# A change to a kernel

A Trainium2 kernel in raw Bass. Each change is traced through the code before it is run; then its result is given, and at the end why.

## The inputs

From the reference program:

~~~python
D_MODEL = 1024
BATCH = 1
SEQ = 512
DEPTH = 2
EPS = 1e-6
MLSTM_HEADS = 4
MLSTM_HEAD_DIM = 128
MLSTM_WIDTH = MLSTM_HEADS * MLSTM_HEAD_DIM
MLSTM_CHUNK = 128
CONV_GROUPS = 4
CONV_CH = D_MODEL // 2
CONV_K = 3
IN0_WIDTH = 4 * MLSTM_WIDTH + 2 * MLSTM_HEADS + 3 * CONV_CH
MIX0_WIDTH = MLSTM_WIDTH + CONV_CH
SB_HEADS = 16
SB_HEAD_DIM = D_MODEL // SB_HEADS
SB_BLOCK = 128
PEER_HEADS = 8
PEER_NKEYS = 128
PEER_EXPERTS = PEER_NKEYS * PEER_NKEYS
PEER_QDIM = 256
PEER_HALF = PEER_QDIM // 2
PEER_TOPK = 16
PEER_TOKEN_BLOCK = 128
kernel_name = "hybrid_mlstm_conv_stickbreak_peer"
_drawn_inputs = setup_inputs
def setup_inputs(seed: int = 0) -> dict:
    key = jax.random.key(seed)
    ks = iter(jax.random.split(key, 40))
    nrm = lambda shape, s: jax.random.normal(next(ks), shape, jnp.float32) * s
    gain = lambda n: 1.0 + 0.02 * jax.random.normal(next(ks), (n,), jnp.float32)
    D = D_MODEL
    inp = {}
    inp["x"] = nrm((BATCH, SEQ, D), 1.0)
    inp["c"] = nrm((BATCH, D), 1.0)
    inp["l0_ada_w"] = nrm((D, 6 * D), 0.2 * D ** -0.5)
    inp["l0_ada_b"] = nrm((6 * D,), 0.01)
    inp["l0_norm_mix"] = gain(D)
    inp["l0_w_in"] = nrm((D, IN0_WIDTH), D ** -0.5)
    inp["l0_b_igate"] = nrm((MLSTM_HEADS,), 0.5)
    inp["l0_b_fgate"] = jnp.linspace(3.0, 6.0, MLSTM_HEADS, dtype=jnp.float32) + nrm((MLSTM_HEADS,), 0.1)
    inp["l0_conv_w"] = nrm((CONV_K, CONV_CH), CONV_K ** -0.5)
    inp["l0_mlstm_norm"] = gain(MLSTM_WIDTH)
    inp["l0_w_out"] = nrm((MIX0_WIDTH, D), MIX0_WIDTH ** -0.5)
    inp["l0_norm_ffn"] = gain(D)
    inp["l0_peer_wq"] = nrm((D, PEER_HEADS * PEER_QDIM), D ** -0.5)
    inp["l0_peer_k1"] = nrm((PEER_NKEYS, PEER_HALF), PEER_HALF ** -0.5)
    inp["l0_peer_k2"] = nrm((PEER_NKEYS, PEER_HALF), PEER_HALF ** -0.5)
    inp["l0_peer_u"] = nrm((PEER_EXPERTS, D), D ** -0.5)
    inp["l0_peer_v"] = nrm((PEER_EXPERTS, D), PEER_HEADS ** -0.5)
    inp["l1_ada_w"] = nrm((D, 6 * D), 0.2 * D ** -0.5)
    inp["l1_ada_b"] = nrm((6 * D,), 0.01)
    inp["l1_norm_mix"] = gain(D)
    inp["l1_w_qkv"] = nrm((D, 3 * D), D ** -0.5)
    inp["l1_q_norm"] = gain(SB_HEAD_DIM)
    inp["l1_k_norm"] = gain(SB_HEAD_DIM)
    inp["l1_w_out"] = nrm((D, D), D ** -0.5)
    inp["l1_norm_ffn"] = gain(D)
    inp["l1_peer_wq"] = nrm((D, PEER_HEADS * PEER_QDIM), D ** -0.5)
    inp["l1_peer_k1"] = nrm((PEER_NKEYS, PEER_HALF), PEER_HALF ** -0.5)
    inp["l1_peer_k2"] = nrm((PEER_NKEYS, PEER_HALF), PEER_HALF ** -0.5)
    inp["l1_peer_u"] = nrm((PEER_EXPERTS, D), D ** -0.5)
    inp["l1_peer_v"] = nrm((PEER_EXPERTS, D), PEER_HEADS ** -0.5)
    return inp
def setup_inputs(seed=0):
    import zlib
    import numpy as np
    out = dict(_drawn_inputs(seed))
    spreads = {}
    factors = {'l0_b_igate': 43.312,
     'l0_mlstm_norm': 2.868,
     'l1_ada_b': 2.75,
     'l1_norm_mix': 3.281,
     'l1_q_norm': 6.577,
     'l1_k_norm': 6.454,
     'l1_norm_ffn': 10.156}
    for name, (base, spread) in spreads.items():
        noise = np.random.default_rng([zlib.crc32(name.encode()), seed]).standard_normal(out[name].shape)
        drawn = base * np.exp(spread * noise) if base else spread * noise
        out[name] = __import__('jax').numpy.asarray(drawn.astype(out[name].dtype))
    for name, factor in factors.items():
        out[name] = (out[name] * factor).astype(out[name].dtype)
    return out
~~~

## The kernel

This version passes the check below. Parts that the changes do not touch are left out, as marked.

~~~python
from contextlib import ExitStack
import concourse.bass as bass
from concourse import mybir
F32 = mybir.dt.float32
F32R = mybir.dt.float32r
BF16 = mybir.dt.bfloat16
U32 = mybir.dt.uint32
ALU = mybir.AluOpType
ACT = mybir.ActivationFunctionType
AX_X = mybir.AxisListType.X
ds = bass.ds
P = 128
SEQ = 512
D = 1024
DC = D // P
# ... lines 16 to 65 left out
assert Z_AT < Z_HALF
# ... lines 67 to 75 left out
N_OUT = DC
N_WQ = 2 * PH
N_DENSE = 2 * NKEYS
N_QKV = 3 * DC
IN0 = 0
OUT0 = IN0 + N_IN
WQ0 = OUT0 + N_OUT
DENSE0 = WQ0 + N_WQ
QKV1 = DENSE0 + N_DENSE
OUT1 = QKV1 + N_QKV
WQ1 = OUT1 + N_OUT
DENSE1 = WQ1 + N_WQ
N_TILES = DENSE1 + N_DENSE
WQ = (WQ0, WQ1)
DENSE = (DENSE0, DENSE1)
OUTP = (OUT0, OUT1)
RING = 4
LEAD = 3
ADA = 6 * DC
def evacuators():
    dense = "a" * NKEYS + "n" * (NKEYS - DC) + "d" * DC
    layer = "d" * N_OUT + "a" * N_WQ + dense
    return "a" * N_IN + layer + "a" * N_QKV + layer
COUNTS = {"scores": N_WQ, "sc": N_WQ, "ranked": N_WQ, "gate_arg": 1, "gate_exp": 1, "ex": 3, "ex_tp": 3,
          "exT": 5, "hot": QUADS, "one": QUADS, "one_lo": QUADS, "gate_lo": 1, "g_mm": PAIRS_OF_TOKENS, "g_hi": PAIRS_OF_TOKENS, "g_out": PAIRS_OF_TOKENS, "stored0": 16 * PIECES * ((STORED + 1) // 2), "stored1": 16 * PIECES * (STORED // 2), "picked": 2,
          "h_rows": 1, "u_row": 16 * PICKS // U_ROWS, "v_row": 16 * PICKS // V_ROWS, "dotted": PICKS, "z_gel": 2,
          "added": PICKS, "acc": DENSE_C - 1, "y_rows": 2 * DENSE_C, "turned": DC,
          "gel_stored": 16 * (NKEYS // 4 - 1), "unit0": 16 * NKEYS // UNIT - 16, "unit1": 16 * NKEYS // UNIT, "product": NKEYS, "a_hi": NKEYS,
          "acted": NKEYS}
NORMS = ("n0", "f0", "n1", "f1")
HALVED = ("f0", "f1")
HALF = SEQ // 2
HALF_CH = CH // 2
NORM_COUNTS = {"sq": DC, "acc": DC, "var": 1, "std": 1, "root": 1, "rstd": 1, "y": DC, "hi": DC, "lo": DC}
BY_VECTOR = {"n0": 0, "n1": DC // 2}
SHIFT = {"n0": (0, 0), "f0": (0, 3 * DC), "n1": (1, 0), "f1": (1, 3 * DC)}
def counted(layer):
    return {name: n * layer for name, n in COUNTS.items()}
def normed(tag, name):
    def count(t):
        if t in HALVED:
            return DC + 2 if name in ("sq", "acc") else 2 * NORM_COUNTS[name]
        return NORM_COUNTS[name]
    return sum(count(t) for t in NORMS[:NORMS.index(tag)])
LOW_ROW = 32
KEY_AT = [sum(SEQ - n * P for n in range(j + 1, CH)) for j in range(CH)]
KEPT_KEYS = sum(SEQ - n * P for n in range(CH))
# ... lines 123 to 138 stand in the diff
DOTS_AHEAD = 3
LATE_ROWS = 4
EVAC = evacuators()
assert len(EVAC) == N_TILES
def emptied(kind, t):
    return EVAC[:t + 1].count(kind)
def build(nc, stream, x_t, c, ada, ada_b, gains, gate_b, conv_w, mnorm, keys, qk_norm, u0, v0, u1, v1, out_t):
    ctx = ExitStack()
    base = -(-nc.sbuf_base // 64) * 64
    limit = nc.sbuf_usable_end
    place = [base]
    def sb(name, shape, dt=F32):
        size = mybir.dt.size(dt)
        for n in shape[1:]:
            size *= n
        t = nc.alloc_sbuf_tensor_at(name, shape, dt, offset=place[0])
        place[0] += -(-size // 64) * 64
        assert place[0] <= limit, (name, place[0], limit)
        return t
    ident = sb("ident", [P, P])
    identb = sb("identb", [P, P], BF16)
    ones = sb("ones", [P, P])
    mean = sb("mean", [P, 1])
    root_mean = sb("root_mean", [P, CH])
    halfones = sb("halfones", [P, P])
    negtri = sb("negtri", [P, P])
    masked = sb("masked", [P, P], BF16)
    causal = sb("causal", [P, P])
    rowsel_at = place[0]
    rowsel = sb("rowsel", [LOW_ROW + HEADS, HEADS, P], F32R)
    iota = sb("iota", [P, P])
    mod = sb("mod", [P, 2, ADA])
    adab = sb("adab", [P, 2, ADA])
    gain = sb("gain", [P, 4, DC])
    scol = sb("scol", [P, 4, DC])
    g1p = sb("g1p", [P, 4, DC])
    gateb = sb("gateb", [HEADS, 2])
    convw = sb("convw", [P, HEADS, 3])
    mnormc = sb("mnormc", [P, HEADS])
    qkn = sb("qkn", [P, 2])
    keysT = sb("keysT", [P, 2, 2, NKEYS])
    cvec = sb("cvec", [P, D])
    adacol = sb("adacol", [P, 2])
    gain_b = sb("gain_b", [P, DC])
    grant = sb("grant", [P, 1])
# ... lines 184 to 204 left out
    assert place[0] <= limit
# ... lines 206 to 228 left out
    assert place[0] <= arena + 82 * KB
# ... lines 230 to 241 left out
    assert place[0] <= temp_at + 3 * HEADS * SEQ * 4
# ... lines 243 to 252 left out
    assert place[0] <= arena + 64 * KB
# ... lines 254 to 259 left out
    assert place[0] >= arena + 80 * KB
# ... lines 261 to 271 left out
    ada_out = sb("ada_out", [P, ADA_SPARE, D])
    place[0] = arena + 64 * KB
    ada_mid = sb("ada_mid", [P, ADA_SPARE, D])
# ... lines 275 to 296 left out
    assert place[0] <= limit - 4 * SEQ * 4
# ... lines 298 to 309 left out
    assert place[0] <= limit - 4 * DENSE_T * 4 - (limit % 64)
# ... lines 311 to 323 left out
    assert place[0] <= ranked_end
# ... lines 325 to 344 left out
    def S(name):
        if name not in sems:
            sems[name] = ctx.enter_context(nc.semaphore(name))
        return sems[name]
# ... lines 349 to 366 left out
    def _(sp_):
        def load(i, s):
            sp_.dma_start(raw[:, s, :], stream[ds(i * RING + s, 1), :, :].rearrange("a p n -> p (a n)")
                          ).then_inc(landed[s], 16)
        def load_x(q):
            rows = slice(2 * q, 2 * q + 2)
            sp_.dma_start(xT[:, rows, :], x_t[:, rows, :]).then_inc(S(f"x_landed{q}"), 16)
        def load_first_ada(k):
            sp_.dma_start(ada_first[:, k, :, :], ada[0:2 * DC].rearrange("(s k) p n -> k p s n", s=2)[k]
                          ).then_inc(S(f"ada_part{k}"), 16)
        sp_.dma_start(cvec[:], c.partition_broadcast(P)).then_inc(S("c_landed"), 16)
        load_first_ada(0)
        load_x(0)
        load_x(1)
        load_first_ada(1)
        load_x(2)
        load_x(3)
        load(0, 0)
        load(0, 1)
        load_first_ada(2)
        load(0, 2)
        load(0, 3)
        for k in range(3, DC):
            load_first_ada(k)
        def load_after(t, off=0):
            sp_.wait_ge(split_lo, t - RING + 1 + off)
            sp_.dma_start(raw[:, t % RING, :], stream[ds(t + off, 1), :, :].rearrange("a p n -> p (a n)")
                          ).then_inc(landed[t % RING], 16)
        def loads(first, end):
            rounds = (end - first) // RING
            if rounds:
                with sp_.Fori(0, rounds) as i:
                    for t in range(first, first + RING):
                        load_after(t, i * RING)
            for t in range(first + rounds * RING, end):
                load_after(t)
        def load_unit(layer, u):
            past = counted(layer)
            if u >= 2:
                sp_.wait_ge(S("acted"), past["acted"] + UNIT * (u - 1))
            own = ds((u * UNIT - KEPT) % NKEYS, UNIT)
            sp_.dma_start(gates[:, u % 2, :, :, :], g_dram[layer].rearrange("b p e t -> p b e t")[
                :, :, own, :]).then_inc(S(f"unit{u % 2}"), 16)
            if u * UNIT >= KEPT:
                if u == 2:
                    for s in range(4):
                        sp_.wait_ge(S(f"gel_stored{s}"), past["gel_stored"] + 16 * (NKEYS // 4 - 1))
                sp_.dma_start(gin[:, u % 2, :, :], gel_dram[layer].rearrange("e p t -> p e t")[
                    :, own, :]).then_inc(S(f"unit{u % 2}"), 16)
        def stack_head(h):
            m, own = h // 2, slice(HD * (h % 2), HD * (h % 2) + HD)
# ... lines 418 to 424 stand in the diff
                for half, x in enumerate(pair):
                    rows = slice(HD * half, HD * half + HD)
                    sp_.dma_start(stacks[h % 2][rows, n, :].bitcast(F32), x[own, :].bitcast(F32)
                                  ).then_inc(S(f"stacked{h % 2}"), 16)
        done = RING
        for layer in range(2):
            past, v0_ = counted(layer), DENSE[layer] + NKEYS
            if layer:
                for h in range(2):
                    loads(done, QKV1 + STACK_FROM[h])
                    stack_head(h)
                    done = QKV1 + STACK_FROM[h]
                loads(done, OUT1 + LEAD + RING)
                for h in range(2, SB_HEADS):
                    stack_head(h)
                done = OUT1 + LEAD + RING
            loads(done, DENSE[layer] + FIRST_UNIT_AT + UNIT_LEAD)
            for s in range(2):
                sp_.wait_ge(S(f"stored{s}"), past[f"stored{s}"] + 16 * PIECES * ((STORED + 1 - s) // 2))
            for s in range(4):
                sp_.wait_ge(S(f"gel_stored{s}"), past["gel_stored"] + 16 * (2 * UNIT // 4))
            for u in range(2):
                load_unit(layer, u)
            for t in range(DENSE[layer] + FIRST_UNIT_AT + UNIT_LEAD, v0_ + NKEYS):
                u, r = divmod(t - v0_ + 1, UNIT)
                if r == 0 and 2 <= u < NKEYS // UNIT:
                    load_unit(layer, u)
                load_after(t)
            done = v0_ + NKEYS
        sp_.wait_ge(S("out_stored"), 16 * DC)
    @block.gpsimd
    def _(pool):
        def link(ins, n=[0]):
            n[0] += 1
            ins.then_inc(S("pool_link"), 1)
            pool.wait_ge(S("pool_link"), n[0])
        for dst, src in ((adab, ada_b), (gain, gains), (gateb, gate_b), (convw, conv_w), (mnormc, mnorm),
                         (keysT, keys), (qkn, qk_norm)):
            pool.dma_start(dst[:], src).then_inc(S("small_landed"), 16)
        pool.memset(mean[:], 1.0 / D).then_inc(S("mean_ready"), 1)
        pool.memset(eps[:], EPS)
        for t, v in ((ident, 0.0), (identb, 0.0), (ones, 1.0), (halfones, 1.0), (negtri, -1.0),
                     (masked, MASKED), (causal, 1.0)):
            pool.memset(t[:], v)
# ... lines 469 to 473 left out
        link(pool.affine_select(out=sel, in_=sel, compare_op=ALU.not_equal, fill=1.0, base=0,
                                pattern=[[-1, HEADS], [0, P]], channel_multiplier=1))
# ... lines 476 to 565 left out
    def _(act):
# ... lines 567 to 573 left out
        def link(ins, n=[0]):
            n[0] += 1
            ins.then_inc(S("act_link"), 1)
            act.wait_ge(S("act_link"), n[0])
# ... lines 578 to 581 left out
        def ada_load(n):
            b = n % 4
            wait(act, S("ada_used"), n - 3)
            act.dma_start((ada_w, ada_more)[b // 2][:, b % 2, :], ada[2 * DC + n]).then_inc(S(f"ada{b}"), 16)
        def v_ada_load(i):
            act.wait_ge(S("ada_used"), 4 * DC + V_COL + max(i - 1, 0))
            act.dma_start(ada_w[:, i % 2, :], ada[6 * DC + V_COL + i]).then_inc(S(f"ada{i % 2}"), 16)
        def spare_load(tile, col, first, i):
            if i >= ADA_SPARE:
                act.wait_ge(S("ada_used"), 4 * DC + col + i - ADA_SPARE + 1)
            b = (first + i) % ADA_SPARE
            act.dma_start(tile[:, b, :], ada[6 * DC + col + i]).then_inc(S(f"ada_part{b}"), 16)
# ... lines 594 to 605 left out
        def norm(tag):
# ... lines 607 to 609 left out
            for k in range(DC):
                act.wait_ge(S("norm_y"), normed(tag, "y") + k + 1)
                act.activation(h_hi[:, k, :], hw[:, k, :], ACT.Identity, bias=mod[:, l, part + k:part + k + 1]
# ... lines 613 to 635 left out
        def head_work(h, step, beside=None):
# ... lines 637 to 642 left out
            elif step == 2:
# ... lines 644 to 651 left out
            elif step == 3:
# ... lines 653 to 657 left out
        for m in range(N_IN):
# ... lines 659 to 671 left out
            elif which == 0:
                act.activation(qT[:, k, :], b[:], ACT.Copy, scale=float(P) ** -0.5).then_inc(e, 1)
            elif which == 6:
# ... lines 675 to 692 left out
                ada_load(2 * (m - ADA_FROM) + 5)
            if HEADS_FROM <= m < N_IN - 1:
                head_work(*divmod(m - HEADS_FROM, 4), beside=t + 1 + LEAD if m == N_IN - 2 else None)
        def mixed(h):
            act.wait_ge(S("mix"), h + 1)
            act.activation(h_hi[:, h, :], qT[:, h, :], ACT.Copy).then_inc(S("mix_hi"), 1)
        for k in range(1, HEADS):
            conv_high(k)
        high(OUT0 + LEAD)
        for h in range(HEADS - 1):
            mixed(h)
        head_work(HEADS - 1, 3)
        mixed(HEADS - 1)
        def half_square(layer, m, half):
            own, tag = slice(half * HALF, half * HALF + HALF), f"f{layer}"
            if half == 0:
                act.wait_ge(S("x_half"), 2 * layer + m - DC + 3)
            else:
                act.wait_ge(emptied_sem["d"], emptied("d", OUTP[layer] + m))
            act.wait_ge(S("norm_acc"), normed(tag, "acc") + m - 1)
            act.activation(sq[:, m % 2, own], xT[:, m, own], ACT.Square).then_inc(S("norm_sq"), 1)
        def half_root(layer, half):
            own, tag = slice(half * HALF_CH, half * HALF_CH + HALF_CH), f"f{layer}"
            act.wait_ge(S("norm_var"), normed(tag, "var") + half + 1)
            act.activation(root_mean[:, own], root_mean[:, own], ACT.Sqrt).then_inc(S("norm_std"), 1)
        def half_highs(layer, half):
            own, tag = slice(half * HALF, half * HALF + HALF), f"f{layer}"
            l, part = SHIFT[tag]
            for k in range(DC):
                act.wait_ge(S("norm_y"), normed(tag, "y") + half * DC + k + 1)
                act.activation(h_hi[:, k, own], hw[:, k, own], ACT.Identity, bias=mod[:, l, part + k:part + k + 1]
                               ).then_inc(S("norm_hi"), 1)
        def projected_out(layer):
            for m in range(N_OUT):
                t = OUTP[layer] + m
                if m == N_OUT - 2:
                    high(t + LEAD)
                    half_square(layer, m, 0)
                    half_square(layer, m + 1, 0)
                    half_square(layer, m, 1)
                    half_root(layer, 0)
                    high(t + 1 + LEAD)
                    half_square(layer, m + 1, 1)
                    break
# ... lines 737 to 749 stand in the diff
            half_root(layer, 1)
            half_highs(layer, 1)
            def scores_out(m):
                act.wait_ge(S("scores"), past["scores"] + m + 1)
                act.activation(sc[:, m, :, :], misc[m % 2][:].rearrange("p (c n) -> p c n", c=CH),
                               ACT.Copy).then_inc(S("sc"), 1)
            for m in range(N_WQ):
                t = WQ[layer] + m
                high(t + LEAD)
                act.wait_ge(tile_done, t + 1)
                wait(act, S("scores"), past["scores"] + m - 1)
                act.activation(qs[:, m % 2, :], bank[t % RING][:], ACT.Copy
                               ).then_inc(emptied_sem["a"], 1)
                if m:
                    scores_out(m - 1)
            scores_out(N_WQ - 1)
            t0 = DENSE[layer]
            stored = [S(f"gel_stored{s}") for s in range(4)]
            def u_tile(n, off=0, pairs=()):
                t, s = t0 + n, n % 4
                high(t + LEAD, off)
                for p in pairs:
                    gates_high(p)
                act.wait_ge(tile_done, t + 1 + off)
                wait(act, stored[s], past["gel_stored"] + 16 * (n // 4) + off * 4)
                act.activation(gel[:, s, :], bank[t % 2][:, 0:DENSE_T], ACT.Gelu).then_inc(emptied_sem["a"], 1)
                if n < NKEYS - KEPT:
                    act.wait_ge(emptied_sem["a"], emptied("a", t) + off)
                    act.dma_start(gel_dram[layer][ds(n + off, 1)].rearrange("a p t -> p (a t)"), gel[:, s, :]
                                  ).then_inc(stored[s], 16)
                for p in pairs:
                    if p % 2 and p // 2 + 2 < QUADS:
                        low_planes(p // 2 + 2)
            for n in range(4):
                u_tile(n)
            first = 16
            with act.Fori(0, (first - 4) // 4) as i:
                for n in range(4, 8):
                    u_tile(n, i * 4)
            for n in range(first, first + 4):
                u_tile(n)
            act.wait_ge(S("gate_arg"), past["gate_arg"] + 1)
            act.activation(ex[:, 2, :, :], ex[:, 2, :, :], ACT.Exp).then_inc(S("gate_exp"), 1)
            for n in range(first + 4, U_EARLY):
# ... lines 794 to 842 left out
            for v in range(NKEYS):
# ... lines 844 to 851 left out
                if layer == 0 and v % 7 == 0 and v // 7 < V_DOTS:
# ... lines 853 to 865 left out
        peer(0)
        norm("n1")
        act.preload_act_table_set("natural_log_exp_and_others")
        act.activation(negtri_r[:], negtri[:], ACT.Copy)
        act.activation(negones_r[:], ones[:], ACT.Copy, scale=-1.0).then_inc(S("neg"), 1)
        act.activation(half_r[:], halfones[:], ACT.Copy).then_inc(S("half_r"), 1)
        def root(m):
            act.wait_ge(S("qk_ss"), m + 1)
            act.activation(qrs[:], misc[2 + m % 2][:], ACT.Ln, bias=eps[:], scale=1.0 / HD).then_inc(S("qk_ln"), 1)
            act.wait_ge(S("qk_ln"), m + 1)
            act.activation(qrs[:], qrs[:], ACT.Exp, scale=-0.5).then_inc(S("qk_rstd"), 1)
        def v_out(k):
            act.wait_ge(S("av_tp"), k + 1)
            act.activation(av[:, :, k * P:(k + 1) * P], misc[0][:].rearrange("p (c n) -> p c n", c=CH),
                           ACT.Copy).then_inc(S("av_out"), 1)
        def sticks(h, groups):
            for g in groups:
                own = GROUP_KEYS[g]
                act.wait_ge(S("z_abs"), GROUPS * h + g + 1)
                zs = sp[:, h % 2, own]
                act.activation(zs, zs, ACT.Exp, scale=-1.0).then_inc(S("z_exp"), 1)
                act.wait_ge(S("z_exp"), GROUPS * h + g + 1)
                act.activation(zs, zs, ACT.Ln, bias=1.0).then_inc(S("z_ln"), 1)
        for m in range(N_QKV):
            t = QKV1 + m
            high(t + LEAD)
            if m == HEAD_AT[0] + 1:
                sticks(0, range(GROUPS))
            if m == HEAD_AT[1] + 1:
                sticks(1, range(GROUPS - 1))
            act.wait_ge(tile_done, t + 1)
            if m < 2 * DC:
                wait(act, S("qk_done"), m - 1)
                act.activation(qsq[:, m % 2, :], bank[t % RING][:], ACT.Square)
                act.activation(qsq_hi[:, m % 2, :], bank[t % RING][:], ACT.Square)
                act.activation(qf[:, m % 2, :], bank[t % RING][:], ACT.Copy
                               ).then_inc(emptied_sem["a"], 1)
            else:
                if m < 2 * DC + 2:
                    act.wait_ge(S("qk_done"), m - 1)
                wait(act, S("av_tp"), m - 2 * DC - 1)
                act.activation(qf[:, m % 2, :], bank[t % RING][:], ACT.Copy
                               ).then_inc(emptied_sem["a"], 1)
            if 1 <= m <= 2 * DC:
# ... lines 910 to 917 stand in the diff
            wait(act, S("att_out"), h - 1)
            for g, own in enumerate(GROUP_KEYS):
                act.wait_ge(S("logw"), GROUPS * h + g + 1)
                act.activation(att[:, h % 2, own], zgroup(h, g), ACT.Exp).then_inc(S("att"), 1)
        def mixed(h):
            o = HD * (h % 2)
            act.wait_ge(S("att_out"), h + 1)
            act.activation(h_hi[o:o + HD, h // 2, :], obank(h)[o:o + HD, :], ACT.Copy
                           ).then_inc(S("o_hi"), 1)
        for h in range(SB_HEADS):
            if h >= 2:
                sticks(h, range(GROUPS))
            if h >= 1:
                weights(h - 1)
            if h >= 2:
                mixed(h - 2)
        weights(SB_HEADS - 1)
        mixed(SB_HEADS - 2)
        mixed(SB_HEADS - 1)
        projected_out(1)
        peer(1)
        for m in range(DC):
            act.wait_ge(emptied_sem["d"], emptied("d", N_TILES - 1) - DC + m + 1)
            act.dma_start(out_t[:, m, :], xT[:, m, :]).then_inc(S("out_stored"), 16)
    @block.tensor
    def _(pe):
        def tile(t, hi, lo, off=0, ready=None, width=SEQ, more=None):
            b = bank[t % RING]
            pe.wait_ge(split_lo, t + 1 + off)
            if t >= RING:
                k = EVAC[t - RING]
                pe.wait_ge(emptied_sem[k], emptied(k, t - RING) + off)
            for k in range(DC):
                if ready:
                    ready(k)
                wh = w_hi[:, t % RING, k * P:(k + 1) * P]
                wl = w_lo[:, t % RING, k * P:(k + 1) * P]
                out = b[:, 0:width]
                pe.matmul(out, wh, hi(k), start=(k == 0), stop=False)
                pe.matmul(out, wh, lo(k), start=False, stop=False)
                mm = pe.matmul(out, wl, hi(k), start=False, stop=(k == DC - 1))
            if more:
                mm = more(b)
            mm.then_inc(tile_done, 1)
# ... lines 962 to 1041 left out
        def ends_and_first(layer):
            tag, ends, t0 = f"f{layer}", OUTP[layer] + N_OUT - 2, WQ[layer]
# ... lines 1044 to 1134 left out
        def head_work(h, step):
# ... lines 1136 to 1149 left out
            elif step == 1:
# ... lines 1151 to 1160 left out
            elif step == 2:
# ... lines 1162 to 1194 left out
        for m in range(N_IN):
            if m == 0:
                in_tiles()
            elif m >= RING:
# ... lines 1199 to 1245 left out
        for m in range(OUT_FIRST, N_OUT - 2):
            h_tile(OUT0 + m)
        def peer(layer):
# ... lines 1249 to 1256 left out
            for m in range(N_WQ):
                if m == 0:
                    ends_and_first(layer)
                elif m >= 2:
# ... lines 1261 to 1326 left out
        def logits(h, blocks=(3, 2, 1, 0)):
            q, k_hi, k_lo_ = (stacks[h % 2][:, n, :] for n in range(3))
            pe.wait_ge(S(f"stacked{h % 2}"), STACKED * (h // 2 + 1))
            for j in blocks:
# ... lines 1331 to 1340 left out
                elif j < 2:
                    pe.matmul(zq(h, j, j)[:, 0:P], identb[:], masked[:], start=False, stop=True,
                              skip_group_check=True).then_inc(S("z"), 1)
        for m in range(N_QKV):
            if m == 0:
                first_tiles("n1", QKV1)
            elif m >= 2:
# ... lines 1348 to 1398 left out
        for m in range(N_OUT - 2):
# ... lines 1400 to 1402 left out
    def _(dve):
        links = [0]
        def link(ins):
            links[0] += 1
            ins.then_inc(S("dve_link"), 1)
            dve.wait_ge(S("dve_link"), links[0])
        def ada_dot(row, dst):
            dve.tensor_tensor_reduce(row, row, cvec[:], 1.0, 0.0, ALU.mult, ALU.add, dst).then_inc(S("ada_used"), 1)
        def v_mod_dot(i):
            dve.wait_ge(S(f"ada{i % 2}"), 16 * (DC + i // 2 + 1))
            ada_dot(ada_w[:, i % 2, :], mod[:, 1, V_COL + i:V_COL + i + 1])
        def spare_dot(tile, col, r):
            b = r % ADA_SPARE
            dve.wait_ge(S(f"ada_part{b}"), 16 * (r // ADA_SPARE + 2))
            dve.tensor_tensor_reduce(tile[:, b, :], tile[:, b, :], cvec[:], 1.0, 0.0, ALU.mult, ALU.add,
                                     mod[:, 1, col:col + 1]).then_inc(S("ada_used"), 1)
        def biased(first, end):
            return dve.tensor_tensor(mod[:, 1, first:end], mod[:, 1, first:end], adab[:, 1, first:end], ALU.add)
        def columns(n, l, part):
            return dve.scalar_tensor_tensor(out=scol[:, n, :], in0=mod[:, l, part + DC:part + 2 * DC], scalar=1.0,
                                     in1=gain[:, n, :], op0=ALU.add, op1=ALU.mult)
# ... lines 1424 to 1444 left out
        def norm(tag, n):
# ... lines 1446 to 1449 left out
            for k in range(DC):
                dve.wait_ge(S("norm_y"), normed(tag, "y") + k + 1)
                dve.wait_ge(S("norm_hi"), normed(tag, "hi") + k + 1)
                dve.scalar_tensor_tensor(out=h_lo[:, k, :], in0=hw[:, k, :], scalar=mod[:, l, part + k:part + k + 1],
                                         in1=h_hi[:, k, :].bitcast(F32), op0=ALU.add, op1=ALU.subtract
                                         ).then_inc(S("norm_lo"), 1)
        def x_update(t, m, n, off=0, width=SEQ):
# ... lines 1457 to 1460 left out
            dve.scalar_tensor_tensor(out=x, in0=bank[t % RING][:, 0:width], scalar=g1p[:, n, m:m + 1],
                                     in1=x, op0=ALU.mult, op1=ALU.add
                                     ).then_inc(emptied_sem["d"], 1)
        def first_dots(k):
            dve.wait_ge(S(f"ada_part{k}"), 16)
            for n in range(2):
                last = dve.tensor_tensor_reduce(ada_first[:, k, n, :], ada_first[:, k, n, :], cvec[:], 1.0, 0.0,
                                                ALU.mult, ALU.add, mod[:, 0, n * DC + k:n * DC + k + 1])
            link(last)
        def first_columns(k):
            dve.scalar_tensor_tensor(out=scol[:, 0, k:k + 1], in0=mod[:, 0, DC + k:DC + k + 1],
                                     scalar=gain[:, 0, k:k + 1], in1=gain_b[:, k:k + 1], op0=ALU.mult, op1=ALU.add)
            link(dve.tensor_tensor(mod[:, 0, k:k + 1], mod[:, 0, k:k + 1], adab[:, 0, k:k + 1], ALU.add))
# ... lines 1474 to 1477 left out
        link(dve.scalar_tensor_tensor(out=gain_b[:], in0=adab[:, 0, DC:2 * DC], scalar=1.0, in1=gain[:, 0, :],
                                      op0=ALU.add, op1=ALU.mult))
# ... lines 1480 to 1487 left out
        def first_low(k):
            dve.wait_ge(S("norm_hi"), normed("n0", "hi") + k + 1)
            dve.scalar_tensor_tensor(out=h_lo[:, k, :], in0=hw[:, k, :], scalar=mod[:, 0, k:k + 1],
# ... lines 1491 to 1512 left out
        link(dve.scalar_tensor_tensor(out=scanb[:, 0, :, H:], in0=lf[:], scalar=0.0, in1=t1[:],
                                      op0=ALU.min, op1=ALU.subtract))
# ... lines 1515 to 1533 left out
        def first_ada(n):
            b = n % 4
            dve.wait_ge(S(f"ada{b}"), 16 * (n // 4 + 1))
            ada_dot((ada_w, ada_more)[b // 2][:, b % 2, :], mod[:, 0, 2 * DC + n:2 * DC + n + 1])
# ... lines 1538 to 1557 left out
        def head_work(h, step):
# ... lines 1559 to 1574 left out
            elif step == 1:
# ... lines 1576 to 1587 left out
            elif step == 2:
# ... lines 1589 to 1642 left out
        dve.wait_ge(S("ada_used"), 4 * DC)
        link(dve.tensor_tensor(mod[:, 0, 2 * DC:], mod[:, 0, 2 * DC:], adab[:, 0, 2 * DC:], ALU.add))
        columns(1, 0, 3 * DC)
        dve.tensor_scalar(g1p[:, 0, :], mod[:, 0, 2 * DC:3 * DC], 1.0, None, ALU.add)
        link(dve.tensor_scalar(g1p[:, 1, :], mod[:, 0, 5 * DC:6 * DC], 1.0, None, ALU.add))
        def half_update(layer, m, half):
            own, t = slice(half * HALF, half * HALF + HALF), OUTP[layer] + m
            if half == 0:
                dve.wait_ge(S("half_done"), 2 * layer + m - DC + 3)
            else:
                dve.wait_ge(tile_done, t + 1)
            if emptied("d", t) > DC:
                dve.wait_ge(emptied_sem["d"], emptied("d", t) - DC)
            b = misc[m - DC + 4] if half else bank[t % RING]
            dve.scalar_tensor_tensor(out=xT[:, m, own], in0=b[:, own], scalar=g1p[:, 2 * layer, m:m + 1],
                                     in1=xT[:, m, own], op0=ALU.mult, op1=ALU.add
                                     ).then_inc(emptied_sem["d"] if half else S("x_half"), 1)
        def half_add(layer, half):
            own = slice(half * HALF, half * HALF + HALF)
            tag = f"f{layer}"
            dve.wait_ge(S("norm_sq"), normed(tag, "sq") + DC - 1 + 2 * half)
            dve.wait_ge(S("norm_acc"), normed(tag, "acc") + DC - 2 + 2 * half)
            dve.tensor_tensor(acc[:, own], acc[:, own], sq[:, 0, own], ALU.add).then_inc(S("norm_acc"), 1)
        def half_mean(layer, half):
            own = slice(half * HALF_CH, half * HALF_CH + HALF_CH)
            dve.wait_ge(S("norm_acc"), normed(f"f{layer}", "acc") + DC + 2 * half)
            dve.tensor_scalar(root_mean[:, own], misc[0][:, own], EPS, None, ALU.add).then_inc(S("norm_var"), 1)
        def half_root(layer, half):
            own = slice(half * HALF_CH, half * HALF_CH + HALF_CH)
            dve.wait_ge(S("norm_std"), normed(f"f{layer}", "std") + half + 1)
            dve.reciprocal(root_mean[:, own], root_mean[:, own]).then_inc(S("norm_root"), 1)
        def half_scaled(layer, half):
            own, tag = slice(half * HALF, half * HALF + HALF), f"f{layer}"
            dve.wait_ge(S("norm_rstd"), normed(tag, "rstd") + half + 1)
            for k in range(DC):
                dve.scalar_tensor_tensor(out=hw[:, k, own], in0=xT[:, k, own], scalar=scol[:, 2 * layer + 1, k:k + 1],
                                         in1=misc[1][:, own], op0=ALU.mult, op1=ALU.mult).then_inc(S("norm_y"), 1)
        def half_low(layer, half, k):
            own, tag = slice(half * HALF, half * HALF + HALF), f"f{layer}"
            l, part = SHIFT[tag]
            dve.wait_ge(S("norm_y"), normed(tag, "y") + half * DC + k + 1)
            dve.wait_ge(S("norm_hi"), normed(tag, "hi") + half * DC + k + 1)
            dve.scalar_tensor_tensor(out=h_lo[:, k, own], in0=hw[:, k, own], scalar=mod[:, l, part + k:part + k + 1],
                                     in1=h_hi[:, k, own].bitcast(F32), op0=ALU.add, op1=ALU.subtract
                                     ).then_inc(S("norm_lo"), 1)
        def output(layer):
            for m in range(N_OUT - 2):
# ... lines 1690 to 1703 stand in the diff
            half_update(layer, N_OUT - 2, 0)
            half_add(layer, 0)
            half_update(layer, N_OUT - 1, 0)
            half_update(layer, N_OUT - 2, 1)
# ... lines 1708 to 1713 stand in the diff
            half_scaled(layer, 0)
            half_mean(layer, 1)
            half_low(layer, 0, 0)
            half_root(layer, 1)
            for k in range(1, DC):
                half_low(layer, 0, k)
# ... lines 1720 to 1729 stand in the diff
                link(last)
            def top16(values, spare, v, i):
                r = range(CH)
                step([lambda c=c: dve.max(v(c)[:, 0:8], values(c)) for c in r])
                step([lambda c=c: dve.max_index(i(c)[:, 0:8], v(c)[:, 0:8], values(c)) for c in r] +
                     [lambda c=c: dve.match_replace(spare(c), v(c)[:, 0:8], values(c), LOWEST) for c in r])
                step([lambda c=c: dve.max(v(c)[:, 8:16], spare(c)) for c in r])
                return [lambda c=c: dve.max_index(i(c)[:, 8:16], v(c)[:, 8:16], spare(c)) for c in r]
            def rank(m):
                h, half = m // 2, m % 2
                dve.wait_ge(S("sc"), past["sc"] + m + 1)
                for ins in top16(lambda c: sc[:, m, c, :], lambda c: sc2[:, c, :],
                                 lambda c: v16[:, c, h, half, :], lambda c: i16[:, c, h, half, :]):
                    last = ins()
                last.then_inc(S("ranked"), 1)
                dve.wait_ge(S("ranked"), past["ranked"] + m + 1)
            def choose(h):
                at = 0
                for first, end, w in PAIRS:
                    n = end - first
                    last = dve.tensor_tensor(
                        cand[:, :, at:at + n * w].rearrange("p c (a b) -> p c a b", a=n),
                        v16[:, :, h, 0, first:end].unsqueeze(3).to_broadcast([P, CH, n, w]),
                        v16[:, :, h, 1, 0:w].unsqueeze(2).to_broadcast([P, CH, n, w]), ALU.add)
                    at += n * w
                link(last)
                step(top16(lambda c: cand[:, c, :], lambda c: cand2[:, c, :],
                           lambda c: topv[:, c, h, :], lambda c: topi[:, c, h, :]))
            for m in range(N_WQ):
                rank(m)
                if m % 2:
                    choose(m // 2)
            dve.tensor_tensor(ex[:, 2, :, :, :], topv[:], topv[:, :, :, 0:1].to_broadcast([P, CH, PH, TOPK]),
                              ALU.subtract).then_inc(S("gate_arg"), 1)
            at_pair = topi[:].rearrange("p c h k -> p (c h k)")
            ranks = [P, CH * PH, TOPK]
            dve.memset(fifteen[:], TOPK - 1)
            dve.tensor_copy(posf[:, 0], at_pair)
            dve.tensor_copy(i16f[:], i16[:].rearrange("p c h n k -> p (c h) n k"))
            link(dve.tensor_scalar(pos[:, 0], at_pair, 4, None, ALU.logical_shift_right))
            link(dve.tensor_tensor(pos[:, 0], fifteen[:], pos[:, 0], ALU.logical_shift_right))
            dve.tensor_copy(i16d[:, :, :, 0:1], i16f[:, :, :, 0:1])
            dve.tensor_tensor(i16d[:, :, :, 1:], i16f[:, :, :, 1:], i16f[:, :, :, 0:TOPK - 1], ALU.subtract)
            link(dve.tensor_tensor(pos[:, 1], at_pair, pos[:, 0], ALU.bitwise_and))
# ... lines 1774 to 1884 left out
            for v in range(NKEYS):
                if v + LOW_AHEAD < NKEYS:
                    low(DENSE[layer] + NKEYS + v + LOW_AHEAD)
                if v + V_AHEAD < NKEYS:
                    product(v + V_AHEAD)
                if dot_beside(v) is not None:
                    dot(dot_beside(v))
                add_row(v)
                if v + V_AHEAD < NKEYS:
                    a_low(v + V_AHEAD)
                if layer == 0 and v % 7 == 2 and v // 7 < V_DOTS:
                    v_mod_dot(v // 7)
            def summed(c):
                if c < DENSE_C - 1:
                    dve.wait_ge(S("acc"), past["acc"] + c + 1)
                else:
                    dve.wait_ge(tile_done, DENSE[layer] + 2 * NKEYS)
            for c in range(DENSE_C):
                summed(c)
                dve.tensor_copy(y_rows[:, c, SEQ:], sums[c][1][:]).then_inc(S("y_rows"), 1)
            for k in range(DC):
                t = DENSE[layer] + 2 * NKEYS - DC + k
                dve.wait_ge(S("turned"), past["turned"] + k + 1)
                dve.wait_ge(emptied_sem["d"], emptied("d", t) - DC)
                dve.scalar_tensor_tensor(out=xT[:, k, :], in0=misc[k % 4][:],
                                         scalar=g1p[:, 2 * layer + 1, k:k + 1], in1=xT[:, k, :], op0=ALU.mult,
                                         op1=ALU.add).then_inc(emptied_sem["d"], 1)
                if layer == 0 and 0 < k <= BY_VECTOR["n1"]:
                    add_square("n1", k - 1)
        output(0)
        peer(0)
        dve.wait_ge(S("ada_used"), 4 * DC + 2 * DC)
        link(biased(0, 2 * DC))
        link(columns(2, 1, 0))
        root("n1")
        norm("n1", 2)
        def square_low(m):
            dve.wait_ge(emptied_sem["a"], emptied("a", QKV1 + m))
            dve.tensor_tensor(qsq_lo[:], qsq[:, m % 2, :], qsq_hi[:, m % 2, :].bitcast(F32),
                              ALU.subtract).then_inc(S("qsq_lo"), 1)
        square_low(0)
        for m in range(2 * DC):
            dve.wait_ge(S("qk_ss"), m + 1)
            if m + 1 < 2 * DC:
                square_low(m + 1)
            dve.wait_ge(S("qk_rstd"), m + 1)
            which, k = divmod(m, DC)
# ... lines 1932 to 1943 stand in the diff
                dve.wait_ge(S("z"), GROUPS * h + g + 1)
                dve.tensor_scalar(sp[:, h % 2, own].bitcast(U32), zgroup(h, g).bitcast(U32),
                                  NO_SIGN, None, ALU.bitwise_and).then_inc(S("z_abs"), 1)
        def sticks(h):
            for g, own in enumerate(GROUP_KEYS):
                dve.wait_ge(S("z_ln"), GROUPS * h + g + 1)
                dve.scalar_tensor_tensor(out=sp[:, h % 2, own], in0=zgroup(h, g), scalar=0.0,
                                         in1=sp[:, h % 2, own], op0=ALU.max, op1=ALU.add
                                         ).then_inc(S("sp"), 1)
        def stick_lows(h):
            for g, own in enumerate(GROUP_KEYS):
                dve.wait_ge(S("sp_hi"), GROUPS * h + g + 1)
                dve.tensor_tensor(sp_lo[:, own], sp[:, h % 2, own], sp_hi[:, own].bitcast(F32),
                                  ALU.subtract).then_inc(S("sp_lo"), 1)
        def mixed_low(h):
            o = HD * (h % 2)
            dve.wait_ge(S("o_hi"), h + 1)
            dve.tensor_tensor(h_lo[o:o + HD, h // 2, :], obank(h)[o:o + HD, :],
                              h_hi[o:o + HD, h // 2, :].bitcast(F32), ALU.subtract).then_inc(S("o_lo"), 1)
        for h in range(SB_HEADS):
            sizes(h)
            if h >= 3:
                mixed_low(h - 3)
            sticks(h)
            stick_lows(h)
        for h in range(SB_HEADS - 3, SB_HEADS):
            mixed_low(h)
        output(1)
        peer(1)
    ctx.close()
def kernel(**inputs):
    import numpy as np
    import concourse.bacc as bacc
    from concourse.bass_utils import run_bass_kernel_spmd as run
    a = {k: np.asarray(v) for k, v in inputs.items()}
    def tiles(w):
        return w.reshape(DC, P, -1, P).transpose(2, 1, 0, 3).reshape(-1, P, D)
    def expert_tiles(u, v):
        ut = u.reshape(P, NKEYS, DC, P).transpose(1, 3, 2, 0).reshape(NKEYS, P, D)
        vt = np.roll(v.reshape(P, NKEYS, D).transpose(1, 0, 2), KEPT, 0)
        return [ut, vt]
    def col(v, n=D):
        return v.reshape(n // P, P).T
    w_in = a["l0_w_in"]
    W = HEADS * P
# ... lines 1989 to 1996 left out
    data = {
# ... lines 1998 to 2000 left out
        "ada": np.concatenate([a[f"l{l}_ada_w"].T.reshape(ADA, P, D) for l in range(2)]),
        "ada_b": np.stack([col(a[f"l{l}_ada_b"], ADA * P) for l in range(2)], 1),
# ... lines 2003 to 2017 left out
~~~

## The check

Each version is built for the chip and then run in the instruction-level simulator with its race detector on. The run must end, and the outputs must be finite and agree with the reference within bounds. A version can fail by a data race, a semaphore race, a deadlock, NaN or inf, wrong values, a read of memory that it has not written, or a refusal by the build. The simulator fills memory that was never written with NaN and refuses most reads of bytes that still belong to an earlier tile.

## Change 1, to the kernel above

~~~diff
--- before.py
+++ after.py
@@ -123,16 +123,19 @@
 STACKED = 6 * 16
 STACK_FROM = (21, 24)
 HEAD_AT = (20, 22)
-DOTS_FROM = 2
+def dots_of(m):
+    if 2 <= m < 8:
+        return range(m - 2, m - 1)
+    return range(2 * m - 10, 2 * m - 8) if 8 <= m < 17 else range(0)
 def from_key(j):
     return slice(KEY_AT[j], KEY_AT[j] + SEQ - j * P)
 GROUPS = 3
 GROUP_OF = (2, 1, 0, 0)
 GROUP_KEYS = (slice(0, from_key(2).stop), from_key(1), from_key(0))
-OUT_DOTS, V_DOTS, QKV_DOTS = 6, 18, 12
+OUT_DOTS, V_DOTS, QKV_DOTS = 6, 18, 24
 V_COL = OUT_DOTS
 QKV_COL = V_COL + V_DOTS
-OUT1_COL = QKV_COL + QKV_DOTS
+assert QKV_COL + QKV_DOTS == ADA
 N_ADA = 10 * DC
 ADA_SPARE = 4
 OUT_FIRST = 3
@@ -418,7 +421,7 @@
             sp_.wait_ge(S("qk_lo"), 2 * m + 2)
             wait(sp_, S("z"), GROUPS * (h - 1))
             if h == 1:
-                sp_.wait_ge(S("ada_used"), 4 * DC + OUT1_COL)
+                sp_.wait_ge(S("ada_used"), N_ADA)
             sides = ((qk_hi[:, m % 2, 0, :], q_lo[:, m, :]), (qk_hi[:, m % 2, 1, :], qk_hi[:, m % 2, 1, :]),
                      (k_lo[:, m, :], k_lo[:, m, :]))
             for n, pair in enumerate(sides):
@@ -737,13 +740,12 @@
                 if m or layer:
                     high(t + LEAD)
                 square(f"f{layer}", m, (emptied_sem["d"], emptied("d", t)))
-                if m == 0:
+                if layer == 0 and m == 0:
                     for i in range(ADA_SPARE):
-                        spare_load(ada_out, (0, OUT1_COL)[layer], (0, OUT_DOTS + QKV_DOTS)[layer], i)
-                elif layer == 0 and m == 3 or layer and m < 5:
-                    for i in range(2):
-                        spare_load(ada_out, (0, OUT1_COL)[layer], (0, OUT_DOTS + QKV_DOTS)[layer],
-                                   ADA_SPARE + i + (2 * m - 2 if layer else 0))
+                        spare_load(ada_out, 0, 0, i)
+                elif layer == 0 and m == 3:
+                    for i in range(ADA_SPARE, OUT_DOTS):
+                        spare_load(ada_out, 0, 0, i)
         def peer(layer):
             past = counted(layer)
             half_highs(layer, 0)
@@ -910,8 +912,8 @@
                 root(m - 1)
             if m > 2 * DC:
                 v_out(m - 2 * DC - 1)
-            if DOTS_FROM <= m < DOTS_FROM + QKV_DOTS:
-                spare_load(ada_mid, QKV_COL, OUT_DOTS, m - DOTS_FROM)
+            for i in dots_of(m):
+                spare_load(ada_mid, QKV_COL, OUT_DOTS, i)
         sticks(1, range(GROUPS - 1, GROUPS))
         v_out(DC - 1)
         def weights(h):
@@ -1690,14 +1692,7 @@
                 x_update(OUTP[layer] + m, m, 2 * layer)
                 if m:
                     add_square(f"f{layer}", m - 1)
-                if layer and m == 5:
-                    dve.wait_ge(S("ada_used"), 4 * DC + 5 * DC)
-                    link(biased(OUT1_COL, 5 * DC))
-                    columns(3, 1, 3 * DC)
-                if layer and 1 <= m < N_OUT - 2:
-                    for n in range((0, 0, 2, 4, 7, 10)[m], (0, 2, 4, 7, 10, 12)[m]):
-                        spare_dot(ada_out, OUT1_COL + n, OUT_DOTS + QKV_DOTS + n)
-                elif layer == 0 and 3 <= m < N_OUT - 2:
+                if layer == 0 and 3 <= m < N_OUT - 3:
                     for n in (2 * m - 6, 2 * m - 5):
                         spare_dot(ada_out, n, n)
             add_square(f"f{layer}", N_OUT - 3)
@@ -1708,6 +1703,9 @@
             half_mean(layer, 0)
             half_add(layer, 1)
             half_root(layer, 0)
+            if layer == 0:
+                for n in range(OUT_DOTS - 2, OUT_DOTS):
+                    spare_dot(ada_out, n, n)
             half_update(layer, N_OUT - 1, 1)
         def peer(layer):
             past = counted(layer)
@@ -1720,10 +1718,6 @@
             half_scaled(layer, 1)
             for k in range(DC):
                 half_low(layer, 1, k)
-            if layer:
-                dve.wait_ge(S("ada_used"), N_ADA)
-                link(biased(5 * DC, 6 * DC))
-                dve.tensor_scalar(g1p[:, 3, :], mod[:, 1, 5 * DC:6 * DC], 1.0, None, ALU.add)
             def step(instructions):
                 for ins in instructions:
                     last = ins()
@@ -1932,12 +1926,15 @@
             dve.scalar_tensor_tensor(out=(aq, ak)[which][:, k, :], in0=qf[:, m % 2, :],
                                      scalar=qkn[:, which:which + 1], in1=qrs[:], op0=ALU.mult, op1=ALU.mult
                                      ).then_inc(S("qk_done"), 1)
-            if 0 <= m - DOTS_FROM - 1 < QKV_DOTS:
-                i = m - DOTS_FROM - 1
+            for i in dots_of(m - 1):
                 spare_dot(ada_mid, QKV_COL + i, OUT_DOTS + i)
-        dve.wait_ge(S("ada_used"), 4 * DC + OUT1_COL)
-        link(biased(2 * DC, OUT1_COL))
+        for i in [*dots_of(2 * DC - 1), *dots_of(2 * DC)]:
+            spare_dot(ada_mid, QKV_COL + i, OUT_DOTS + i)
+        dve.wait_ge(S("ada_used"), N_ADA)
+        link(biased(2 * DC, 6 * DC))
+        columns(3, 1, 3 * DC)
         dve.tensor_scalar(g1p[:, 2, :], mod[:, 1, 2 * DC:3 * DC], 1.0, None, ALU.add)
+        dve.tensor_scalar(g1p[:, 3, :], mod[:, 1, 5 * DC:6 * DC], 1.0, None, ALU.add)
         def sizes(h):
             wait(dve, S("sp_lo"), GROUPS * (h - 1))
             for g, own in enumerate(GROUP_KEYS):
~~~

### Trace

1. Hunks in order.
- H1: `DOTS_FROM` gives way to `dots_of(m)`; `QKV_DOTS` 12 to 24; `OUT1_COL` removed; new assert.
- H2: the SP wait in `stack_head(1)` on `ada_used` goes from 32+36=68 to `N_ADA`=80.
- H3: ACT `projected_out` loads `ada_out` for layer 0 only.
- H4: ACT QKV loop loads `ada_mid` for `i in dots_of(m)`; semaphores `ada_part0..3`, `ada_used`.
- H5: DVE `output` loses its layer 1 dots, `biased` and `columns(3, ...)`; layer 0 dots at m=3,4 only.
- H6: layer 0 dots 4,5 move behind `half_root(layer, 0)`.
- H7: DVE `peer(1)` loses its `ada_used` wait, `biased(40, 48)` and the `g1p[:, 3, :]` write.
- H8: DVE QKV dots follow `dots_of(m - 1)`, then a tail, wait 80, `biased(16, 48)`, `columns(3, 1, 24)`, two `g1p` writes.

2. Constants. DC=8, ADA=48, V_COL=6, QKV_COL=24, so 24+24=48 meets the assert. `dots_of`: m=2..7 give 0..5 one each; m=8 gives 6,7; m=9 gives 8,9; m=16 gives 22,23. Every i in 0..23 appears once. `ada[48+24+i]` reaches 95 of 96 rows; `mod[:, 1, 24+i]` reaches 47. `ada_used` totals 32+6+18+24=80.

3. Slots. Load i uses b=(6+i)%4; the dot uses r=6+i, b=r%4, waiting `16*(r//4+2)`. Each `ada_part{b}` got 16 from `load_first_ada`, then r=0..3 (32), r=4,5 (48 on b=0,1). i=0: b=2, wait 48, third increment of `ada_part2`. i=2: r=8, b=0, wait 64, fourth. i=23: r=29, b=1, wait 144; b=1 saw the first load plus r=1,5,...,29, nine increments. Counts agree. Load i≥4 waits `ada_used >= 32+24+i-3`, which dot i-4 raises (dot j makes 57+j). That dot followed the wait on the same `ada_part{b}`, so one DMA per semaphore is in flight and the slot's last reader is complete.

4. Can ACT and DVE block each other in the QKV loop? ACT trip m: wait `qk_done >= m-1`, squares, `root(m-1)`, loads. DVE trip m: `square_low(m+1)`, wait `qk_rstd >= m+1` (ACT trip m+1), `qk_done`, then dots of ACT trip m-1.
- m=6: load 4 needs dot 0, DVE trip 3, which needs ACT trip 4.
- m=8: loads 6,7 need dots 2,3, DVE trips 5,6; trip 6 needs `root(6)` in ACT trip 7.
- m=9: loads 8,9 need dots 4,5, DVE trips 7,8. Trip 8 needs `square_low(9)` and `root(8)`, both from ACT trip 9 ahead of the loads. `root(8)` needs `qk_ss >= 9`, fed by `square_low(8)` in DVE trip 7.
- m=10: loads 10,11 need dots 6,7, DVE trip 9, needing `root(9)` of ACT trip 10, also ahead of the loads.
- m=16: loads 22,23 need dots 18,19 = `dots_of(14)`, DVE trip 15, needing `root(15)`, issued in ACT trip 16 under `1 <= m <= 2 * DC`.
- Tail dots 20..23 wait on loads of trips 15,16.
No cycle forms between these two. PE's placement of `qk_ss` (lines 1348 to 1398) is left out.

5. SP wait at 80. `stack_head(1)` comes after `loads(done, QKV1 + 24)`, so every QKV tile is loaded before SP stops. Dot 23 needs ACT trip 16 only, and `logits(1)` is wanted from `HEAD_AT[1]`=22. Reaching 80 does not depend on stack 1. The wait covers the last `ada_mid` reader, as 68 did before; the placement of `stacks` is left out.

6. Layer 0 dots 4,5 moved later. ACT loads 4,5 at m=3 wait `ada_used >= 33, 34`, dots 0,1 at DVE m=3, unchanged. Increment order on `ada_used` stays 33..38, and `v_ada_load(0)` waits 38. The dots now run after `half_root(0, 0)` and before `half_update(0, 7, 1)` and `peer(0)`. ACT writes `qs` only after tile WQ0, which needs `half_low(0, 0, ·)`, later in DVE order than these dots. Whether `ada_out` overlaps a buffer written in that window rests on left-out allocation lines.

7. `biased(16, 48)` behind wait 80: all dots complete, and `link` orders it before the three readers of `mod`. Columns 16..47 are each biased once; 0..15 by `biased(0, 16)`. Operands are SBUF fp32, all from partition 0. ACT's `half_highs(1, ·)` reads `mod[:, 1, 24+k]` after `norm_y`, raised by DVE far later.

8. The unlinked writes: `columns(3, 1, 3 * DC)` writes `scol[:, 3, :]`, then `g1p[:, 2, :]`, then `g1p[:, 3, :]`, none with an increment. Readers are on DVE: `x_update(OUT1, 0, 2)`, `half_scaled(1, 0)` with `scol[:, 3, k]`, and `peer(1)` with `g1p[:, 3, k]`. Is a same-engine read-after-write left open? The Trainium skill, "VectorE: DVE Perf Modes", states such a read of a pointer scalar is stale without a semaphore or an intervening DVE op. Next comes `sizes(0)`, raising `z_abs`; ACT turns it into `z_ln`, which `sticks(0)` on DVE waits for. A later DVE instruction thus completes before any reader issues, and the Trainium skill, "PSUM — Partial Sum Buffer", gives VectorE's queue as strict FIFO. `sizes(2)` also waits on DVE's own `sp_lo >= 3`.

9. ACT's early `sticks(0)` at trip 21 needs `z_abs`, so DVE must pass wait 80 first: needs only trip 16 loads. No stall becomes permanent.

10. Removed waits. H5's wait at 72 and H7's wait at 80 are subsumed by the earlier wait at 80. H3's layer 1 loads into `ada_out` vanish with their dots and their `ada_part` counts, which the new r=18..29 take over with the same b sequence. H7's `link` counter is local and self-consistent; the top-16 steps link themselves.

11. Lifetime of `ada_mid` at arena+64 KB. Loads ran in ACT trips 2..13 before, now 2..16; dots end after DVE trip 15 rather than in trip 14. Neighbours in that window include the `qf` Copy at m=16, `v_out(0)` writing `av` at trip 17, the last `ak` writes, GpSimd hi/lo splits, `stack_head(0)`. `v_out(0)` is not ordered after dots 20..23 by any printed wait. Whether `av` or another of these shares bytes with `ada_mid` is decided in left-out lines.

12. Weighing. Counts, slots and waits close; no cycle appears. The riskiest new access is the late reload of `ada_mid` slots, closed by `act.wait_ge(S("ada_used"), 4 * DC + col + i - ADA_SPARE + 1)` and, against stack 1, by the SP wait at `N_ADA`. Residual risk is a race through unprinted aliasing in steps 6 and 11. On the printed lines the forecast is a pass.

Verdict before the run: it passes the check (chance of passing: 72 in 100).

### Result

The version passed the check. It also gave the right result on a Trainium2 chip.

## Why change 1 passed

A near version deadlocked:

~~~text
DeadlockException: Deadlock detected!
simulate(): machine quiescent with 18 timeline(s) still parked — deadlock:
  core 0 I-19948: parked on SemWait { wait: SyncWait { sync_type: semaphore, id: 107, ant_name: Some("emptied_a"), wait_mode: sem_ge_imm, wait_value: Some(195), wait_reg: None }, receive_overhead_ns: 12 }
  core 0 I-2592: parked on SemWait { wait: SyncWait { sync_type: semaphore, id: 104, ant_name: Some("split_hi"), wait_mode: sem_ge_reg, wait_value: None, wait_reg: Some("Pool_tmp_2589") }, receive_overhead_ns: 35 }
[cut]
~~~

From that version to this one:

~~~diff
--- before.py
+++ after.py
@@ -1929,5 +1929,5 @@
             for i in dots_of(m - 1):
                 spare_dot(ada_mid, QKV_COL + i, OUT_DOTS + i)
-        for i in dots_of(2 * DC):
+        for i in [*dots_of(2 * DC - 1), *dots_of(2 * DC)]:
             spare_dot(ada_mid, QKV_COL + i, OUT_DOTS + i)
         dve.wait_ge(S("ada_used"), N_ADA)
~~~

The tightest place is the `ada_used` count. ScalarE loads `dots_of(m)` in its trip m. VectorE dots one trip late, `dots_of(m - 1)`, and its loop ends at m=15, covering i=0..19. That leaves `dots_of(15)` = 20,21 and `dots_of(16)` = 22,23 for the tail. `for i in [*dots_of(2 * DC - 1), *dots_of(2 * DC)]` runs all four, so the count reaches 32+6+18+24 = 80 = `N_ADA`. The rule comes from the code: every `spare_load` needs its `spare_dot`, because a wait passes only when its count is raised.

The near version's tail ran only 22,23. The count stops at 78, so `dve.wait_ge(S("ada_used"), N_ADA)` and the same wait in `stack_head(1)` can never pass. VectorE never reaches `sizes(0)`, so `z_abs` never rises. SP stops in `stack_head(1)` with tiles up to QKV1+23 loaded and never loads tile QKV1+24. ScalarE cannot pass trip 21: it likely parks in `high(t + LEAD)` for that tile (the body of `high` is left out), and otherwise in `sticks(0, range(GROUPS))` just after, both ahead of that trip's `qf` Copy. ScalarE then raises no more `emptied_a` and issues no more `high`. That fits I-19948 waiting for `emptied_a` at 195 (likely TensorE) and I-2592 waiting on `split_hi` with a Pool register. Both are downstream waiters, and 195 cannot be recounted because `N_IN` is left out; the printed part of the message shows no `ada_used` line.

The trace in hindsight. Steps 2 and 4 decided it: 24 distinct loads, a total of 80, and "Tail dots 20..23", the pair of `dots_of` calls whose first half the near version lacked. Step 3's waits recount to 48, 64 and 144. Left-out lines underlie step 4 (TensorE's `qk_ss`), step 5 (placement of `stacks`), step 6 (tile WQ0 needing `half_low`, placement of `ada_out`) and step 11 (placement of `ada_mid` against `av`). The pass with the race detector on settles the aliasing doubts of steps 6 and 11 for the simulator. The chip run gave the right result.

To carry over. When loads and their consumers follow one index function with the consumer a trip behind, list the indices that the consumer's loop misses at its end, check that the tail covers each of them, and add the increments up to the constant that later waits use.
